# A change to a kernel

A Trainium2 kernel in raw Bass. Each change is traced through the code before it is run; then its result is given, and at the end why.

## The inputs

From the reference program:

~~~python
D_MODEL = 1024
BATCH = 1
SEQ = 512
DEPTH = 2
ATT_HEADS = 8
ATT_HEAD_DIM = 64
ATT_WIDTH = ATT_HEADS * ATT_HEAD_DIM
DILATED_PATTERNS = ((128, 1), (512, 4), (2048, 16))
ATT_BLOCK = 128
ROPE_THETA = 500000.0
ROPE_DIM = ATT_HEAD_DIM // 4
MLSTM_HEADS = 4
MLSTM_HEAD_DIM = 128
MLSTM_WIDTH = MLSTM_HEADS * MLSTM_HEAD_DIM
MLSTM_CHUNK = 64
CONV_WIDTH = 4
FORGET_BIAS = 3.0
D_FF = 4 * D_MODEL
NORM_EPS = 1e-6
COL_AQ = 0
COL_AK = COL_AQ + ATT_WIDTH
COL_AV = COL_AK + ATT_WIDTH
COL_MQ = COL_AV + ATT_WIDTH
COL_MK = COL_MQ + MLSTM_WIDTH
COL_MV = COL_MK + MLSTM_WIDTH
COL_MO = COL_MV + MLSTM_WIDTH
COL_MI = COL_MO + MLSTM_WIDTH
COL_MF = COL_MI + MLSTM_HEADS
COL_GA = COL_MF + MLSTM_HEADS
COL_GB = COL_GA + D_MODEL
D_IN = COL_GB + D_MODEL
DEPTH_2 = 1
SSD_HEADS = 16
SSD_HEAD_DIM = 64
SSD_INNER = SSD_HEADS * SSD_HEAD_DIM
SSD_GROUPS = 2
SSD_STATE = 128
SSD_CONV_DIM = SSD_INNER + 2 * SSD_GROUPS * SSD_STATE
SSD_CHUNK = 128
ATT_KV_HEADS = 2
IDX_HEADS = 4
def setup_inputs(seed=0):
    out = dict(first_inputs(seed))
    for name, value in second_inputs(seed + 1).items():
        if name != "x":
            out[name + "_2"] = value
    return out
def setup_inputs(seed=0):
    import zlib
    import numpy as np
    out = dict(_drawn_inputs(seed))
    spreads = {}
    factors = {'conv_b': 3.061}
    for name, (base, spread) in spreads.items():
        noise = np.random.default_rng([zlib.crc32(name.encode()), seed]).standard_normal(out[name].shape)
        drawn = base * np.exp(spread * noise) if base else spread * noise
        out[name] = jnp.asarray(drawn.astype(out[name].dtype))
    for name, factor in factors.items():
        out[name] = (out[name] * factor).astype(out[name].dtype)
    return out
~~~

## The kernel

This version passes the check below. Parts that the changes do not touch are left out, as marked.

~~~python
import math
from contextlib import ExitStack
import numpy as np
import concourse.bass as bass
from concourse import mybir
F32 = mybir.dt.float32
F32R = mybir.dt.float32r
I32 = mybir.dt.int32
ACT = mybir.ActivationFunctionType
ALU = mybir.AluOpType
AX = mybir.AxisListType
P = 128
T = 512
TT = T // P
D = 1024
KD = D // P
# ... lines 17 to 19 left out
SLOT = 2048
UC = SLOT // KD
UT = UC // P
ARENA = 25728
HEADS, HD = 8, 64
# ... lines 25 to 80 left out
    side, begin, budget = None, 0, 0
    def __init__(self, k, name, prev):
        self.k, self.name, self.prev, self.ends = k, name, prev, []
        self.base = dict(k.tallies.get(name, {}))
    def beside(self, side, begin, budget):
        self.side, self.begin, self.budget = side, begin, budget
# ... lines 87 to 95 left out
    def sem(self, name):
        key = f"{self.name}_{name}"
        if key not in self.k.named:
            self.k.named[key] = self.k.new_sem(key)
        return self.k.named[key]
    def at(self, name, n):
        return self.sem(name), n + self.base.get(name, 0)
# ... lines 103 to 116 left out
class Kern:
# ... lines 118 to 122 left out
    def at(self, name, off, cols, dt=F32, parts=P):
        assert off + cols <= self.arena_words, (name, off, cols)
        key = name, off, cols, dt, parts
        if key not in self.tiles:
            same = sum(1 for known in self.tiles if known[0] == name)
            self.tiles[key] = self.nc.alloc_sbuf_tensor_at(f"{name}_{same}" if same else name, [parts, cols], dt,
                                                           offset=self.arena + 4 * off)
        return self.tiles[key]
# ... lines 131 to 144 left out
    def hh(self, i):
        return self.hhi[:, i * T:(i + 1) * T]
    def hl(self, i):
        return self.hlo[:, i * T:(i + 1) * T]
    def stream_sems(self):
        self.landed = [self.new_sem(f"unit_landed_{i}") for i in range(2)]
        self.hi_done = self.new_sem("unit_hi_done")
        self.split = self.new_sem("unit_split")
        self.unit_used = self.new_sem("unit_used")
        self.units = 0
CHUNKS = SLOT // T
def wait_split(k, pe, u0, du=0, part=CHUNKS):
    pe.wait_ge(k.split, du * CHUNKS + (u0 * CHUNKS + part))
def parts(i, cols):
    return ((i + 1) * cols - 1) // T + 1
def units(k, n):
    k.units += n
    return k.units - n
def load_unit(k, sp, u0, du, src, cols):
    slot = k.slot(u0)
    if not (isinstance(du, int) and u0 + du < 2):
        sp.wait_ge(k.split, du * CHUNKS + (u0 - 1) * CHUNKS)
    n = src.shape[1]
    dst = k.wraw[:, slot * SLOT:slot * SLOT + n * cols].rearrange("p (k n) -> p k n", n=cols)
    sp.dma_start(dst, src).then_inc(k.landed[slot], 16)
def hi_unit(k, act, u0, du):
    slot = k.slot(u0)
    act.wait_ge(k.landed[slot], du * 8 + 16 * (u0 // 2 + 1))
    if not (isinstance(du, int) and u0 + du < 2):
# ... lines 174 to 183 stand in the diff
            .then_inc(k.split, 1)
    def one(slot, value):
        pool.wait_ge(k.hi_done, value)
        for a in range(slot * SLOT, (slot + 1) * SLOT, T):
            chunk(a)
    for c in range(CHUNKS):
        pool.wait_ge(k.hi_done, c + 1)
        chunk(c * T)
    one(1, 2 * CHUNKS)
    with pool.Fori(1, n // 2) as i:
        one(0, i * (2 * CHUNKS) + CHUNKS)
        one(1, i * (2 * CHUNKS) + 2 * CHUNKS)
    if n % 2:
        one(0, n * CHUNKS)
def fm_unit(k, pe, u0, kt, cols, xh, xl, outs, ready=None, done=None, between=None):
    a = k.slot(u0) * SLOT
    if ready:
        for i in range(kt):
            w = [slice(a + i * cols + c * P, a + i * cols + (c + 1) * P) for c in range(len(outs))]
            pe.wait_ge(*ready.at("hi", i + 1))
            for c, out in enumerate(outs):
                pe.matmul(out, k.whi[:, w[c]], xh(i), start=i == 0, stop=False, skip_group_check=True)
                pe.matmul(out, k.wlo[:, w[c]], xh(i), start=False, stop=False, skip_group_check=True)
            pe.wait_ge(*ready.at("lo", i + 1))
            for c, out in enumerate(outs):
                mm = pe.matmul(out, k.whi[:, w[c]], xl(i), start=False, stop=i == kt - 1, skip_group_check=True)
# ... lines 210 to 212 left out
    for c, out in enumerate(outs):
        for i in range(kt):
            w = slice(a + i * cols + c * P, a + i * cols + (c + 1) * P)
            pe.matmul(out, k.whi[:, w], xh(i), start=i == 0, stop=False)
            pe.matmul(out, k.whi[:, w], xl(i), start=False, stop=False)
# ... lines 218 to 223 left out
def fm_lead(k, pe, u, kt, cols, hand, outs, done):
    a = k.slot(u) * SLOT
    for i in range(kt):
# ... lines 227 to 229 left out
        for c, out in enumerate(outs):
            w = slice(a + i * cols + c * P, a + i * cols + (c + 1) * P)
            pe.matmul(out, k.whi[:, w], k.hh(i), start=i == 0, stop=False, skip_group_check=True)
            pe.matmul(out, k.wlo[:, w], k.hh(i), start=False, stop=False, skip_group_check=True)
    for c, out in enumerate(outs):
        for i in range(kt):
            w = slice(a + i * cols + c * P, a + i * cols + (c + 1) * P)
            if c == 0:
                pe.wait_ge(*hand.at("lo", i + 1))
            mm = pe.matmul(out, k.whi[:, w], k.hl(i), start=False, stop=i == kt - 1, skip_group_check=True)
# ... lines 240 to 242 left out
class Hand(Stage):
    ACC, SUMS, RSTD = 5, 6, 7
    def __init__(self, k, prev, tile, w, at, rstd, seed=KD - 1):
# ... lines 246 to 256 left out
    def x(self, t):
        return self.k.xT[:, t * T:(t + 1) * T]
    def hi(self, act, t):
        act.wait_ge(*self.tile(t))
        act.activation(self.k.hh(t), self.x(t), ACT.Copy, scale=self.w(t)).then_inc(self.sem("hi"), 1)
    def lo(self, dve, t):
        dve.wait_ge(*self.at("hi", t + 1))
        dve.scalar_tensor_tensor(self.k.hl(t), self.x(t), self.w(t), self.k.hh(t), ALU.mult, ALU.subtract)\
# ... lines 265 to 270 left out
        t, ps = self.order[n], self.k.ps[:, self.ACC, :]
# ... lines 272 to 299 left out
    def act(self, act):
# ... lines 301 to 305 left out
        act.activation(k.root[:, 0:TT], k.ps[:, self.SUMS, 0:TT], ACT.Sqrt, bias=k.eps[:, 0:1],
                       scale=1.0 / D).then_inc(self.sem("root"), 1)
# ... lines 308 to 310 left out
        act.activation(self.rstd, k.ps[:, self.RSTD, :], ACT.Copy).then_inc(self.sem("rstd"), 1)
    def diagonals(self, act, diag, cols, name):
        for i in range(TT):
            act.activation(diag[:, i * P:(i + 1) * P], self.k.const(C_ID), ACT.Copy, scale=cols[:, i:i + 1])\
# ... lines 315 to 319 left out
class TwoNorms(Hand):
# ... lines 321 to 330 left out
        t, ps = self.order[n], self.k.ps[:, self.ACC2, :]
# ... lines 332 to 356 left out
    def act(self, act):
# ... lines 358 to 362 left out
        act.activation(k.root[:, 0:TT], k.ps[:, self.SUMS, 0:TT], ACT.Sqrt, bias=k.eps[:, 0:1],
                       scale=1.0 / D).then_inc(self.sem("root"), 1)
        act.wait_ge(*self.at("first", 3))
        act.activation(self.root2, self.m2, ACT.Sqrt, bias=k.eps[:, 0:1], scale=1.0 / D)\
# ... lines 367 to 371 left out
        act.activation(self.rstd, k.ps[:, self.RSTD, :], ACT.Copy).then_inc(self.sem("rstd"), 1)
# ... lines 373 to 387 left out
        self.hand = hand
# ... lines 389 to 396 left out
class LastNorm(Hand):
# ... lines 398 to 404 left out
    def tile_act(self, act, t):
# ... lines 406 to 410 left out
        act.activation(self.x(t), self.x(t), ACT.Copy, scale=self.w(t)).then_inc(self.sem("hi"), 1)
    def tile_dve(self, dve, t):
        if t >= 2:
            self.add(dve, t - 1)
    def last_dve(self, dve):
        self.add(dve, KD - 1)
    def add(self, dve, t):
        dve.wait_ge(*self.at("squared", t + 1))
        if t > 1:
            dve.wait_ge(*self.at("added", t - 1))
        dve.tensor_tensor(self.acc, self.acc, self.sq[(t - 1) % self.SLOTS], ALU.add).then_inc(self.sem("added"), 1)
    def act(self, act):
        k = self.k
        act.activation(k.eps[:, 4:5], k.eps[:, 0:1], ACT.Sqrt)
        act.wait_ge(*self.at("sums", 1))
        act.activation(k.root[:, 0:TT], k.ps[:, self.SUMS, 0:TT], ACT.Sqrt, bias=k.eps[:, 0:1],
                       scale=1.0 / D).then_inc(self.sem("root"), 1)
class Job:
    def __init__(self, who, evac, c=None, tm=None, need=(), rows=P, post=None, move=None):
        self.who, self.evac, self.c, self.tm, self.need, self.rows, self.post = who, evac, c, tm, need, rows, post
        self.move, self.us = move, None
class Jobs(Stage):
    PIECE, LATER = 6, 4
    def __init__(self, k, name, prev, hand, before):
        super().__init__(k, name, prev)
        self.units, self.jobs, self.pieces = [], [], []
# ... lines 437 to 443 stand in the diff
        n = {f"bank{b}": (len(self.jobs) + 3 - b) // 4 for b in range(4)}
        return {**n, "job": self.early, "post": self.posts}
    def unit(self, src, kt, cols, xh, xl, jobs):
        u = units(self.k, 1)
        lead = not self.units
        short = not lead and self.words < SLOT
        self.words = kt * cols
        self.units.append((u, src, cols))
        for job in jobs:
            job.n, job.u, job.kt, job.cols, job.xh, job.xl = len(self.jobs), u, kt, cols, xh, xl
# ... lines 454 to 459 stand in the diff
            if job.post:
                self.posts += 1
            job.posts = self.posts
            if job.move:
                self.moves[len(self.units) - 1 + self.LATER] = job
            self.jobs.append(job)
            if lead:
                if job.last:
                    self.pieces.append(jobs)
                job.end = 1
                continue
            if job.c is not None:
                steps = [(job, None, i) for i in range(kt)]
                per = self.PIECE // 3
            else:
                steps = [(job, t, i) for t in range(job.tm[0], job.tm[1]) for i in range(kt)]
                per = self.PIECE * 2 // 3
            for a in range(0, len(steps), per):
                self.pieces.append(steps[a:a + per])
            job.end = len(self.pieces)
        return len(self.pieces)
    def wide(self, srcs, xh, xl, jobs):
        us = [units(self.k, 1) for _ in srcs]
        short = self.words < SLOT
        self.words = SLOT
        self.units += [(u, src, T) for u, src in zip(us, srcs)]
        for job in jobs:
# ... lines 487 to 491 left out
            self.jobs.append(job)
        half, per = KD // 2, self.PIECE // 3
        for n in range(2):
            for job in jobs:
                for a in range(n * half, (n + 1) * half, per):
                    self.pieces.append([(job, job.tm[0], i) for i in range(a, a + per)])
                job.end = len(self.pieces)
            if n == 0:
                self.marks.append((len(self.pieces), us[0]))
        return len(self.pieces)
    def wide_pe(self, pe, job, t, i):
# ... lines 503 to 505 left out
        a = k.slot(u) * SLOT + r * T
# ... lines 507 to 512 left out
        tok, w, out = slice(t * P, (t + 1) * P), slice(a, a + T), k.ps[:, b, :]
        pe.matmul(out, job.xh(i)[:, tok], k.whi[:, w], start=i == 0, stop=False, skip_group_check=True)
        pe.matmul(out, job.xl(i)[:, tok], k.whi[:, w], start=False, stop=False, skip_group_check=True)
        mm = pe.matmul(out, job.xh(i)[:, tok], k.wlo[:, w], start=False, stop=i == KD - 1, skip_group_check=True)
        if i == KD - 1:
            mm.then_inc(k.unit_used if job.last else self.sem("job"), 1)
# ... lines 519 to 528 left out
    def sp(self, sp):
        for n, (u, src, cols) in enumerate(self.units):
            if u:
                load_unit(self.k, sp, u, 0, src, cols)
            if n in self.moves:
                sp.wait_ge(*self.posted(self.moves[n]))
                self.moves[n].move(sp)
# ... lines 536 to 544 left out
    def lead_pe(self, pe, jobs):
        k = self.k
        for job in jobs:
            for s, v in job.need:
                pe.wait_ge(s, v)
        fm_lead(k, pe, jobs[0].u, jobs[0].kt, jobs[0].cols, self.hand, [k.ps[:, job.n, :] for job in jobs],
                [k.unit_used if job.last else self.sem("job") for job in jobs])
# ... lines 552 to 565 left out
    def step_pe(self, pe, job, t, i):
        k = self.k
        b, a = job.n % 4, k.slot(job.u) * SLOT + i * job.cols
        t0 = 0 if t is None else job.tm[0]
        if job.chunked and t in (None, t0) and i and parts(i, job.cols) > parts(i - 1, job.cols):
            wait_split(k, pe, job.u, part=parts(i, job.cols))
        if i == 0 and t in (None, t0):
# ... lines 573 to 575 left out
            for s, v in job.need:
                pe.wait_ge(s, v)
        if t is None:
            w = slice(a + job.c * P, a + job.c * P + job.rows)
            out, ops = k.ps[0:job.rows, b, :], [(k.whi[:, w], job.xh(i)), (k.whi[:, w], job.xl(i)),
# ... lines 581 to 583 left out
        else:
            _, t1, off, width, pitch = job.tm
            w = slice(a + off, a + off + width)
            tok = slice(t * P, (t + 1) * P)
            out = k.ps[:, b, (t - t0) * pitch:(t - t0) * pitch + width]
            ops = [(job.xh(i)[:, tok], k.whi[:, w]), (job.xl(i)[:, tok], k.whi[:, w]),
# ... lines 590 to 595 left out
            mm.then_inc(k.unit_used if job.last else self.sem("job"), 1)
# ... lines 597 to 619 left out
    def __init__(self, k, name, prev, jobs, upto=None, ends=None):
# ... lines 621 to 629 left out
class Rope(Stage):
    UNITS = 4
    def __init__(self, k, name, prev, qk, swapped):
        super().__init__(k, name, prev)
        self.qk, self.swapped = qk, swapped
        self.ends = [self.at("turned", self.UNITS)]
    def tally(self):
        return {"swapped": 64 * self.UNITS, "cos": self.UNITS, "sin": self.UNITS, "turned": self.UNITS}
    def move(self, j):
        half, w = ROPE_DIM // 2, slice(2 * j * T, (2 * j + 2) * T)
# ... lines 640 to 648 left out
    def dve(self, dve):
        k = self.k
        self.join(dve)
        both = lambda x: x.unsqueeze(1).broadcast_to([P, 2, T])
        for j in range(self.UNITS):
            self.side_out("dve", dve, 3 * j, 3 * self.UNITS)
            scale = -HD ** -0.5 if j < self.UNITS // 2 else 1.0
            w = slice(2 * j * T, (2 * j + 2) * T)
# ... lines 657 to 659 left out
            dve.scalar_tensor_tensor(tiles, tiles, scale, both(k.cos[:, :]), ALU.mult, ALU.mult)\
               .then_inc(self.sem("cos"), 1)
            self.side_out("dve", dve, 3 * j + 1, 3 * self.UNITS)
            dve.scalar_tensor_tensor(swapped, swapped, scale, both(k.sin[:, :]), ALU.mult, ALU.mult)\
# ... lines 664 to 667 left out
            dve.tensor_tensor(tiles, tiles, swapped, ALU.add).then_inc(self.sem("turned"), 1)
# ... lines 669 to 671 left out
class Attention(Stage):
    def __init__(self, k, name, prev, q, kk, v, mask, scr, ns, yhi, ylo, bias=None):
# ... lines 674 to 688 left out
    def tally(self):
        return {**{name: 2 * self.N for name in ("masked", "exp", "probs", "turned", "copied")},
# ... lines 691 to 695 left out
    def pe(self, pe):
        k = self.k
        self.join(pe)
        for n in range(self.N + 3):
# ... lines 700 to 709 left out
            if p is not None:
                pe.wait_ge(*self.at("copied", 2 * (n - 2)))
# ... lines 712 to 722 left out
            if 0 <= m < self.N:
                for j in range(2):
                    pe.wait_ge(*self.at("probs", 2 * m + j + 1))
                    if 2 * m + j:
                        pe.wait_ge(*self.at("copied", 2 * m + j))
# ... lines 728 to 730 left out
                    tr.then_inc(self.sem("turned"), 1)
# ... lines 732 to 765 left out
    def act(self, act):
        k = self.k
        self.join(act)
        for n in range(self.N + 3):
            self.side_out("act", act, 3 * n, self.steps)
            if n < self.N:
                w = (n % TT + 1) * P
                for j in range(2):
                    c = 2 * n + j
                    act.wait_ge(*self.at("masked", c + 1))
                    if n >= TT:
                        act.wait_ge(*self.at("turned", c - 2 * TT + 1))
                    act.activation(self.probs(n, j), self.ns[:, j * T:j * T + w],
                                   ACT.Exp, bias=self.stat[:, c:c + 1], scale=-1.0,
                                   accum_out=self.stat[:, 32 + c:33 + c]).then_inc(self.sem("exp"), 1)
            p = self.ended(n - 3)
            if p is not None:
                act.wait_ge(*self.at("values", p + 1))
                more = {"bias": self.bias(p)} if self.bias else {}
                act.activation(self.tile(self.yhi, p), k.ps[:, 7, :], ACT.Identity if self.bias else ACT.Copy,
                               **more).then_inc(self.sem("hi"), 1)
            m = n - 2
            if 0 <= m < self.N:
                p, i = divmod(m, TT)
                for j in range(2):
                    act.wait_ge(*self.at("turned", 2 * m + j + 1))
# ... lines 792 to 795 left out
                    act.activation(dst[:, :, 0:P],
                                   k.ps[:, 6, 0:(i + 1) * P].rearrange("p (b q) -> p b q", q=P),
                                   ACT.Copy).then_inc(self.sem("copied"), 1)
class Conv(Stage):
# ... lines 800 to 810 left out
        job = self.jobs[t]
        return self.side.posted(job) if job.post else self.side.read(job)
    def act(self, act):
        k = self.k
        self.join(act)
        for p in range(0, self.tiles + self.ahead, 2):
            if p < self.tiles:
                self.side.emit_out("act", act, self.jobs[p + 1].end)
            for t in range(p, min(p + 2, self.tiles)):
                act.wait_ge(*self.ready(t))
                act.activation(self.dst[:, t * T:(t + 1) * T], self.tap(t, 0), ACT.Identity,
                               bias=k.col(self.bcol + t), scale=k.col(self.wcol + t))\
# ... lines 823 to 851 left out
    def __init__(self, k, name, prev, tmp, out, w, pre, also=None):
# ... lines 853 to 897 left out
class Turn(Stage):
# ... lines 899 to 902 left out
    def tally(self):
        return {"turned": 1, "cols": 1}
    def pe(self, pe):
        k, p, n = self.k, slice(self.p0, self.p0 + self.n), self.n
# ... lines 907 to 910 left out
        tr.then_inc(self.sem("turned"), 1)
    def dve(self, dve):
        self.join(dve)
        dve.wait_ge(*self.at("turned", 1))
# ... lines 915 to 967 left out
class Mlstm(Stage):
# ... lines 969 to 1120 left out
    def act(self, act):
        k = self.k
        self.join(act)
        for n in range(MH * TT):
# ... lines 1125 to 1128 left out
            act.activation(e, e, ACT.Exp, scale=-1.0).then_inc(self.sem("decay"), 1)
        self.side_out("act", act, MH * (TT + 1), self.steps)
        act.wait_ge(*self.at("ssq", MH))
        act.activation(k.stat[:, 32:48], k.stat[:, 16:32], ACT.Sqrt, bias=k.eps[:, 0:1], scale=1.0 / MD)\
           .then_inc(self.sem("root"), 1)
        for h in range(MH):
            self.side_out("act", act, MH * (TT + 1) + 3 + h, self.steps)
            act.wait_ge(*self.at("yt", h + 1))
            act.activation(self.yhi[:, h * T:(h + 1) * T], self.yt[:, h * T:(h + 1) * T], ACT.Copy)\
               .then_inc(self.sem("hi"), 1)
# ... lines 1139 to 1149 left out
class Branches(Jobs):
# ... lines 1151 to 1157 left out
    def gate(self, wgate, half, bias=None, free=()):
        k = self.k
        self.gates = []
        for j in range(2):
            jobs = []
            for t in range(2 * j, 2 * j + 2):
# ... lines 1164 to 1169 left out
                def post(act, g=g, t=t):
                    more = {} if bias is None else {"bias": bias(4 * half + t)}
                    return act.activation(g, g, ACT.Tanh, scale=0.5, **more)
                jobs.append(Job("dve", evac, c=t % 2, post=post))
            at = self.unit(wgate(half * 512 + j * UC), KD, UC, k.hh, k.hl, jobs)
            self.gates += jobs
        return at
    def up(self, wup, kt, y, half, add, need=(), free=()):
# ... lines 1178 to 1180 left out
        for j in range(nup):
            jobs = []
            for c in range(w // P):
# ... lines 1184 to 1198 left out
                jobs.append(Job("dve", evac, c=c, need=need if t == 0 else ()))
# ... lines 1200 to 1202 left out
class Split(Stage):
    def __init__(self, k, name, prev, x, hi, lo, upto, tile, part=None):
        super().__init__(k, name, prev)
        self.x, self.hi, self.lo, self.upto, self.tile = x, hi, lo, upto, tile
# ... lines 1207 to 1212 left out
    def act(self, act):
        for t in range(self.t0, self.upto):
            s, v = self.tile(t)
            act.wait_ge(s, v)
            act.activation(self.hi[:, t * T:(t + 1) * T], self.x[:, t * T:(t + 1) * T], ACT.Copy)\
               .then_inc(self.sem("hi"), 1)
# ... lines 1219 to 1225 left out
class OutProj(Stage):
# ... lines 1227 to 1258 left out
        self.hand.ahead = self.u0 + 6
    def dve(self, dve):
        k = self.k
        for j in range(4):
            for c in range(2 * j, 2 * j + 2):
# ... lines 1264 to 1267 left out
                x = k.xT[:, c * T:(c + 1) * T]
# ... lines 1269 to 1280 left out
class Up(Stage):
# ... lines 1282 to 1296 left out
    def pe(self, pe):
        k = self.k
        def unit(j, du):
# ... lines 1300 to 1311 left out
            fm_unit(k, pe, self.u0 + j, KD, UC, k.hh, k.hl, outs, between=between).then_inc(k.unit_used, 1)
# ... lines 1313 to 1317 left out
    def out(self, x, j, du):
        w = UT * T
        return x[:, bass.ds(du * w + j * w, w)]
    def act(self, act):
        k = self.k
        def unit(j, du):
            w = UT * T
# ... lines 1325 to 1333 left out
            act.activation(self.out(self.fhi, j, du), f, ACT.Copy).then_inc(self.sem("hi"), 1)
# ... lines 1335 to 1339 left out
    def dve(self, dve):
        k = self.k
        self.join(dve)
        rstd = self.rstd.unsqueeze(1).broadcast_to([P, UT, T])
        def unit(j, du):
            w = UT * T
# ... lines 1346 to 1360 left out
class Glu(Stage):
# ... lines 1362 to 1377 left out
    def pe(self, pe):
        k = self.k
        def pair(i):
            first = isinstance(i, int)
            for j in range(2):
# ... lines 1383 to 1392 left out
                fm_unit(k, pe, self.u0 + j, KD, UC, k.hh, k.hl, outs,
# ... lines 1394 to 1397 left out
    def act(self, act):
        k = self.k
        def pair(i):
# ... lines 1401 to 1406 left out
            act.activation(self.tiles(self.fhi, i), self.f, ACT.Copy).then_inc(self.sem("hi"), 1)
        self.pairs(act, pair)
    def dve(self, dve):
        k = self.k
        self.join(dve)
        rstd = self.rstd.unsqueeze(1).broadcast_to([P, UT, T])
# ... lines 1413 to 1431 left out
class Down(Stage):
    hand = None
# ... lines 1434 to 1450 left out
    def pe(self, pe):
        k = self.k
        def unit(j, du, first=False, last=False):
            a = k.slot(self.u0 + j) * SLOT
            wait_split(k, pe, self.u0 + j, du)
            pe.wait_ge(*self.up.at("lo", du + (j + 1)))
            for n, c in enumerate((4, 5, 6, 7, 0, 1, 2, 3) if first else range(KD)):
# ... lines 1458 to 1460 left out
                for i in range(2):
                    w = slice(a + i * D + c * P, a + i * D + (c + 1) * P)
                    x = bass.ds(du * (2 * T) + (j * 2 + i) * T, T)
                    pe.matmul(k.ps[:, c, :], k.whi[:, w], self.fhi[:, x], start=first and i == 0,
                              stop=False, skip_group_check=True)
                    pe.matmul(k.ps[:, c, :], k.whi[:, w], self.flo[:, x], start=False, stop=False,
# ... lines 1467 to 1499 left out
    def dve(self, dve):
        k = self.k
        for c in range(KD):
# ... lines 1503 to 1506 left out
            x = k.xT[:, c * T:(c + 1) * T]
# ... lines 1508 to 1512 left out
class Params(Stage):
# ... lines 1514 to 1519 left out
    def turn_norm(self, pe):
        k = self.k
        pe.transpose(k.ps[:, 7, 0:KD], self.nrow[0:KD, :], k.const(C_ID)[0:KD, 0:KD])\
          .then_inc(self.sem("turned"), 1)
    def norm_dve(self, dve):
        k = self.k
        dve.wait_ge(*self.at("turned", 1))
        dve.tensor_copy(k.first[:, :], k.ps[:, 7, 0:KD]).then_inc(self.sem("cols"), 1)
    def turn(self, pe):
# ... lines 1529 to 1533 left out
        tr.then_inc(self.sem("turned"), 1)
    def dve(self, dve):
        k = self.k
        dve.wait_ge(*self.at("turned", 2))
# ... lines 1538 to 1548 left out
class Loads(Stage):
    def __init__(self, k, name, prev, params, angles, table, units):
        super().__init__(k, name, prev)
        self.params, self.angles, self.table, self.units = params, angles, table, units
    def sp(self, sp):
        k, p = self.k, self.params
# ... lines 1555 to 1561 left out
        sp.dma_start(k.cst[:, C_QK:C_INV], self.table[:, C_QK:C_INV]).then_inc(self.sem("table"), 16)
class Spread(Stage):
    def __init__(self, k, name, prev, bcasts):
        super().__init__(k, name, prev)
        self.bcasts = bcasts
        self.ends = [self.at("landed", 16 * len(bcasts))]
    def tally(self):
        return {"landed": 16 * len(self.bcasts)}
    def act(self, act):
        for dst, src in self.bcasts:
            act.dma_start(dst, src).then_inc(self.sem("landed"), 16)
class Fill(Stage):
    def __init__(self, k, name, prev, fills):
        super().__init__(k, name, prev)
        self.fills = fills
        self.ends = [self.at("filled", len(fills))]
    def tally(self):
        return {"filled": len(self.fills)}
    def dve(self, dve):
        self.join(dve)
        for ap, value in self.fills:
            dve.memset(ap, value).then_inc(self.sem("filled"), 1)
class Setup(Stage):
    def __init__(self, k, name, prev, x, params, loads):
        super().__init__(k, name, prev)
        self.x, self.params, self.loads = x, params, loads
# ... lines 1588 to 1594 stand in the diff
        self.params.turn_norm(pe)
        for t in range(TT):
            pe.wait_ge(*self.at(f"x{t}", 16))
            for c in range(KD):
                if t == 0 and c == KD - 1:
                    pe.wait_ge(*self.params.at("cols", 1))
                tr = pe.transpose(k.ps[:, c, t * P:(t + 1) * P],
                                  self.xtm[:, t * D + c * P:t * D + (c + 1) * P], k.const(C_ID))
                if t == TT - 1:
                    tr.then_inc(self.sem("turned"), 1)
    def act(self, act):
        k = self.k
# ... lines 1607 to 1619 stand in the diff
        self.hand.ahead = 2
    def dve(self, dve):
        k = self.k
# ... lines 1623 to 1632 stand in the diff
        for n in range(KD - 1):
            self.hand.add(dve, n)
class Angles(Stage):
    def __init__(self, k, name, prev, positions, table, at):
        super().__init__(k, name, prev)
        self.positions, self.table = positions, table
        self.posi = k.at("setup_positions", at[0], T, I32)
        self.w = [k.at(f"setup_w{i}", a, T) for i, a in enumerate(at[1:])]
        self.ends = [self.at("step", 16)]
    def loads(self, sp):
        sp.dma_start(self.k.cst[:, C_INV:C_END], self.table[:, C_INV:C_END]).then_inc(self.sem("pos"), 16)
        sp.dma_start(self.posi[:, :], self.positions.broadcast_to([P, T])).then_inc(self.sem("pos"), 16)
    def first(self, dve):
        k = self.k
        step = self.sem("step")
        dve.wait_ge(*self.at("pos", 32))
        pos, ang, rs, _ = (w[:, :] for w in self.w)
        dve.tensor_copy(pos, self.posi[:, :]).then_inc(step, 1)
        dve.wait_ge(step, 1)
        dve.tensor_scalar(ang, pos, k.cst[:, C_INV:C_INV + 1], None, ALU.mult).then_inc(step, 1)
        dve.wait_ge(step, 2)
        self.reduced(dve, rs, 0.0, 0.0, 2)
    def dve(self, dve):
        dve.wait_ge(*self.at("step", 9))
        self.reduced(dve, self.w[3][:, :], 0.25, math.pi / 2, 9)
    def reduced(self, dve, out, turn, shift, done):
# ... lines 1659 to 1662 left out
        hi = 6.28125
# ... lines 1664 to 1753 left out
class SsdPrep(Stage):
# ... lines 1755 to 1759 left out
    def pe(self, pe):
        k = self.k
        self.join(pe)
        for c in range(10):
# ... lines 1764 to 1769 left out
            tr.then_inc(self.sem("turned"), 1)
            self.side_pe(pe, c, self.STEPS)
        pe.wait_ge(*self.conv.at("silu", 12))
        for g in range(SG):
            for t in range(TT):
                a = slice((8 + g) * T + t * P, (8 + g) * T + (t + 1) * P)
                b = slice((10 + g) * T + t * P, (10 + g) * T + (t + 1) * P)
# ... lines 1777 to 1783 left out
    def act(self, act):
        k = self.k
        self.join(act)
        for c in range(0, 10, 2):
            self.side_out("act", act, c, self.STEPS)
            act.wait_ge(*self.at("turned", c + 1))
            act.activation(self.tm(c), k.ps[:, 4, :].rearrange("p (t f) -> p t f", t=TT), ACT.Copy)\
               .then_inc(self.sem("tm_act"), 1)
    def dve(self, dve):
        k = self.k
        self.join(dve)
        for c in range(1, 10, 2):
            self.side_out("dve", dve, c, self.STEPS)
            dve.wait_ge(*self.at("turned", c + 1))
# ... lines 1798 to 1805 left out
class Ssd(Stage):
# ... lines 1807 to 1863 left out
        bank = lambda b: k.ps[:, b:b + 2, :].rearrange("p b (h d) -> p (b h) d", d=SHD)
# ... lines 1865 to 1937 left out
    def act(self, act):
# ... lines 1939 to 1954 left out
        act.activation(k.stat[:, 4:8], k.stat[:, 0:4], ACT.Sqrt, bias=k.eps[:, 0:1], scale=1.0 / D)\
           .then_inc(self.sem("root"), 1)
        self.side_out("act", act, self.STEPS, self.STEPS)
class SsdOut(Stage):
# ... lines 1959 to 1962 left out
    def tally(self):
        return {"turned": KD, "hi": KD, "lo": KD}
    def pe(self, pe):
        k = self.k
        self.join(pe)
        for c in range(KD):
# ... lines 1969 to 1973 left out
            tr.then_inc(self.sem("turned"), 1)
            self.side_pe(pe, c, KD)
    def act(self, act):
        k = self.k
        self.join(act)
        for c in range(KD):
            if c % 2 == 0:
                self.side_out("act", act, c, KD)
            act.wait_ge(*self.at("turned", c + 1))
            act.activation(self.yhi[:, c * T:(c + 1) * T], k.ps[:, 4 + c % 4, :], ACT.Copy,
                           scale=k.col(self.wcol + c)).then_inc(self.sem("hi"), 1)
# ... lines 1985 to 1994 left out
class PoolMix(Stage):
# ... lines 1996 to 2011 left out
    def act(self, act):
# ... lines 2013 to 2015 left out
        for g in range(len(WINDOWS)):
            self.side_out("act", act, g, 5)
            act.wait_ge(*self.at("mixed", g + 1))
            act.activation(self.yhi[:, g * T:(g + 1) * T], k.ps[:, 4 + g, :], ACT.Copy,
                           scale=k.col(self.scol + g)).then_inc(self.sem("hi"), 1)
# ... lines 2021 to 2056 left out
class Dup(Stage):
    def __init__(self, k, name, prev, pairs):
        super().__init__(k, name, prev)
        self.pairs = pairs
        self.ends = [self.at("copied", 16 * len(pairs))]
    def act(self, act):
        self.join(act)
        for dst, src in self.pairs:
            act.dma_start(dst, src).then_inc(self.sem("copied"), 16)
class Select(Stage):
# ... lines 2067 to 2072 left out
    def pe(self, pe):
        k = self.k
        self.join(pe)
        for n in range((TT - 1) * IH):
# ... lines 2077 to 2079 left out
            r = slice(h % 2 * HD, (h % 2 + 1) * HD)
# ... lines 2081 to 2140 left out
class Store(Stage):
# ... lines 2142 to 2145 left out
    def pe(self, pe):
        k = self.k
        for t in range(TT):
            for c in range(KD):
# ... lines 2150 to 2155 left out
                tr = pe.transpose(k.ps[:, 2 * t + c // 4, c % 4 * P:(c % 4 + 1) * P],
                                  k.xT[:, c * T + t * P:c * T + (t + 1) * P], k.const(C_ID))
                if c % 4 == 3:
                    tr.then_inc(self.sem("turned"), 1)
# ... lines 2160 to 2163 left out
    def act(self, act):
        k = self.k
        self.join(act)
        for t in range(TT):
            act.wait_ge(*self.at("turned", 2 * t + 1))
            act.activation(self.half(t, 0), k.ps[:, 2 * t, :], ACT.Copy, scale=k.rtok[:, t:t + 1])\
               .then_inc(self.sem("low"), 1)
    def dve(self, dve):
        k = self.k
        self.join(dve)
        for t in range(TT):
            dve.wait_ge(*self.at("turned", 2 * t + 2))
# ... lines 2176 to 2216 left out
def adder(k, st):
    def add(cls, *a, prev=None, **kw):
        stage = cls(k, *a[:1], st[-1:] if prev is None else prev, *a[1:], **kw)
        stage.settle()
        st.append(stage)
        return stage
    return add
def first_steps(k, A, table, st):
    sets = []
    for l in range(DEPTH + 1):
# ... lines 2227 to 2239 left out
        sets.append((rows, k.pall[:, l * NPC:(l + 1) * NPC]))
    angles = Angles(k, "angles", [], A["positions"], table, (4096, 4608, 5120, 8224, 8736))
    params = Params(k, "all_params", sets, rows_of(A["norm_mix_w"], 0, 0, KD), 19008)
    loads = Loads(k, "loads", [], params, angles, table, [(weight(A["w_in"], 0, 0, D, AQ, UC), UC)])
    setup = Setup(k, "setup", [], A["x"], params, loads)
    params.free = setup.tile(KD - 1)
    st += [loads, setup]
    return setup, angles, params
def norm_col(k, l, c):
    return lambda t: k.col(l * NPC + c + t)
def first_layer(k, l, A, st, before, setup, angles, params):
# ... lines 2251 to 2261 left out
    mv = k.at("mv", o_mv, TT * MH * (MD + 1))
    mo = k.at("mo", o_mo, 4 * T)
    cv = k.at("conv_in", o_cv, 8 * (T + CONV - 1))
    mqk = k.at("conv_out", o_qk, 8 * T)
    vb = k.at("token_bias", o_vb, 520)
    rstd = k.at("rstd", 25184, T)[:, :]
    tmp = k.at("softplus_tmp", o_scr, 512)
    k.gr = k.at("gate_rows", o_scr + Mlstm.H_AT, 3 * T)
    k.gm = k.at("gate_maxima", o_mo + 2 * T, T)
    swapped = k.at("rope_swapped", o_ya, 8 * T)
    if l == 0:
        setup.swapped, setup.angles = swapped[:, :], angles
    ya = [k.at(f"ya_{p}", o_ya + i * 2048, 2048, F32R) for i, p in enumerate(("hi", "lo"))]
    yb = [k.at(f"yb_{p}", o_qk + i * 2048, 2048, F32R) for i, p in enumerate(("hi", "lo"))]
    before.hand = hand = Hand(k, [before], before.tile, norm_col(k, l, NMIX) if l else lambda t: k.first[:, t:t + 1],
                              20480, rstd)
    hand.settle()
    st += [hand] if l else [params, hand]
    spread = add(Spread, "spread", [(vb[:, a:a + n], A["b_in"][l:l + 1, c:c + n].broadcast_to([P, n]))
                                        for a, c, n in ((0, MV, 512), (512, MI, 8))])
    mv4 = mv[:, :].rearrange("p (t h d) -> p t h d", h=MH, d=MD + 1)
    cv3 = cv[:, :].rearrange("p (t w) -> p t w", w=T + CONV - 1)
    fill = add(Fill, "fill", [(mv[:, :].rearrange("p (g d) -> p g d", d=MD + 1)[:, :, MD:MD + 1], 1.0),
                              (cv3[:, :, 0:CONV - 1], 0.0)] + ([(swapped[:, :], 0.0)] if l else []), prev=[])
    w_in = A["w_in"]
# ... lines 2287 to 2293 stand in the diff
        def evac(dve, bank):
            for s, n in waits:
                dve.wait_ge(s, n)
            return dve.tensor_tensor(dst, k.ps[:, bank, :], rstd, ALU.mult)
        return Job("dve", evac, c=c % UT, post=post)
    def biased(dst, c, bcol, move=None):
        job = scaled(dst, c, lambda act: act.activation(dst, dst, ACT.Identity, bias=k.col(c0 + bcol)))
        job.move = move
        return job
    def wide(c0, job):
        return side.wide([weight(w_in, l, r, D // 2, c0, T) for r in (0, D // 2)], k.hh, k.hl,
                         [job(t) for t in range(TT)])
    def att_values(t):
        return Job("dve", lambda dve, bank: dve.tensor_scalar(
            v[:, t * T:(t + 1) * T], k.ps[:, bank, :], k.rtok[:, t:t + 1], None, ALU.mult), tm=(t, t + 1, 0, T, T))
    def conv_in(t):
        a = t * (T + CONV - 1) + CONV - 1
        return biased(cv[:, a:a + T], t, B1 + 12 + t)
    def values(t):
        def evac(dve, bank):
            for sem, n in spread.ends:
                dve.wait_ge(sem, n)
            return dve.scalar_tensor_tensor(
                mv4[:, t, :, 0:MD], k.ps[:, bank, :].rearrange("p (h d) -> p h d", d=MD), k.rtok[:, t:t + 1],
                vb[:, 0:T].rearrange("p (h d) -> p h d", d=MD), ALU.mult, ALU.add)
        return Job("dve", evac, tm=(t, t + 1, 0, T, T))
    def out_gate(t, waits=()):
        dst = mo[:, t * T:(t + 1) * T]
        return scaled(dst, t, lambda act: act.activation(
            dst, dst, ACT.Tanh, scale=0.5, bias=k.hbias[:, l * 20 + t:l * 20 + t + 1]), waits)
# ... lines 2324 to 2335 left out
    side.hooks = {1: [params.turn], 4: [hand.sums], 8: [hand.spread]} if l == 0 else \
# ... lines 2337 to 2351 left out
    def up(n, half, need, free):
        w, y = (("w_proj_att", ya), ("w_proj_mlstm", yb))[n]
        side.up(lambda c, cols: weight(A[w], l, 0, 512, c, cols), 4, (tiles(y[0]), tiles(y[1])), half, n > 0,
                need=need, free=free)
    if l == 0:
        st.append(angles)
    st.append(side)
    rest = add(Rest, "to_gates", side, gates_at + BESIDE1["turn"], gates_at, prev=[])
    at = gates_at + BESIDE1["turn"]
    if l == 0:
        rotary = Rotary(k, "rotary", [angles], angles)
        st.append(rotary)
# ... lines 2364 to 2368 left out
    at = forget.beside(side, at, BESIDE1["forget"])
    gates = add(Gates, "decay", spf, g8, k.maxima[l:l + 1, :])
    at = gates.beside(side, at, BESIDE1["gates"])
    rest = add(Rest, "to_rope", side, max(at, qkv_at), qk_at, prev=[])
    rope.prev = [rest, setup, rotary] if l == 0 else [rest]
    rope.settle()
    st.append(rope)
    at = rope.beside(side, max(at, qkv_at), BESIDE1["rope"])
# ... lines 2377 to 2381 left out
    at = att.beside(side, at, BESIDE1["att"])
# ... lines 2383 to 2385 left out
    st.append(conv)
    at = conv.beside(side, at, BESIDE1["conv"])
# ... lines 2388 to 2401 left out
    st.append(mlstm)
    at = mlstm.beside(side, at, BESIDE1["mlstm"])
# ... lines 2404 to 2410 left out
    proj.hand = hand = Hand(k, [proj], proj.tile, norm_col(k, l, NMLP), o_cv, rstd, seed=2)
    hand.settle()
    st.append(hand)
    f = [k.at(f"ff_{p}", i * 8192, 8192, F32R) for i, p in enumerate(("hi", "lo"))]
    scr = [k.at(f"ff_{p}", 16384 + i * 2048, 2048) for i, p in enumerate(("relu", "square"))]
    before = proj
    for half in range(2):
# ... lines 2418 to 2420 left out
        st.append(up)
        before = add(Down, "down", up, lambda j, i, half=half: weight(
            A["w_ff2"], l, i * 256 + (half * DFF // 2 + j * 256), 256, 0, D), 8, *f)
    return before
def second_layer(k, A, out, st, before):
# ... lines 2426 to 2442 left out
    s, at = {}, 0
# ... lines 2444 to 2451 left out
    before.hand = hand = TwoNorms(k, [before], before.tile, lambda t: k.fw[:, t:t + 1],
                                  lambda t: k.col(c0 + S_FIN1 + t), lambda t: k.fw[:, KD + t:KD + t + 1], 20480, rstd)
# ... lines 2454 to 2457 left out
    st.append(hand)
# ... lines 2459 to 2475 left out
    side = Branches(k, "side", hand, before, g, merged)
    def plain(c0, cols, jobs):
        return side.unit(weight(w_in, l, 0, D, c0, cols), KD, cols, k.hh, k.hl, jobs)
    def silu_z(j, t):
        return Job("act", lambda act, bank: act.activation(
            sz[:, t * D + j * T:t * D + (j + 1) * T], k.ps[:, bank, :], ACT.Silu, scale=k.rtok[:, t:t + 1]),
            tm=(t, t + 1, 0, T, T))
    def scaled(dve, dst, bank, p=slice(0, P), scale=1.0):
        return dve.scalar_tensor_tensor(dst, k.ps[p, bank, :], scale, rstd[p], ALU.mult, ALU.mult)
    def copy(dst, c, scale=1.0):
        return Job("dve", lambda dve, bank: scaled(dve, dst, bank, scale=scale), c=c)
    def k_out(dve, bank):
        scaled(dve, kd[0][0:HD, :], bank, slice(0, HD))
        return scaled(dve, kd[1][HD:P, :], bank, slice(HD, P))
# ... lines 2490 to 2493 left out
    def keys_out(dve, bank):
        scaled(dve, kd[0][HD:HD + IH, :], bank, slice(HD, HD + IH), IH ** -0.5 * HD ** -0.5)
        return scaled(dve, ki[0:HD, :], bank, slice(0, HD))
    def dt_out(dve, cols):
        for sem, n in spread.ends:
# ... lines 2499 to 2503 left out
    def xbc_unit(j):
        plain(XBC2 + j * UC, UC, [copy(xbc3[:, t, CONV - 1:], t % UT) for t in (2 * j, 2 * j + 1)])
        xbc_jobs.extend(side.jobs[-2:])
    def z_units(j):
        side.wide([weight(w_in, l, r, D // 2, Z2 + j * T, T) for r in (0, D // 2)], k.hh, k.hl,
# ... lines 2509 to 2512 left out
    dt_at = plain(DT2, SH, [Job("dve", lambda dve, bank: scaled(dve, dt_rows[0:SH, :], bank, slice(0, SH)),
# ... lines 2514 to 2522 left out
    side.hooks = {4: [hand.sums], 8: [hand.spread]}
# ... lines 2524 to 2529 left out
    st.append(side)
    at = dt_at + BESIDE2["turn"]
# ... lines 2532 to 2534 left out
        for sem, n in spread.ends:
# ... lines 2536 to 2538 left out
    at = dt.beside(side, at, BESIDE2["dt"])
    first = FirstNorm(k, hand)
    st.append(first)
    decay = add(DtPrep, "decay", rows, s, prev=[dt, first, Keys([dt.at("exp", 2)])])
    at = decay.beside(side, at, BESIDE2["decay"])
    conv = add(Conv, "conv", xbc, c, 12, c0 + S_CW, c0 + S_CB, xbc_jobs, 1, prev=[fill])
    at = conv.beside(side, at, BESIDE2["conv"])
    prep = add(SsdPrep, "prep", conv, c, xs, bt, cb, prev=[decay])
    assert xbc_jobs[-1].end <= at < z_at
    at = prep.beside(side, at, z_at - at)
    both = Dup(k, "dup_keys", [Keys(keys)], [(ki[HD:P, :], ki[0:HD, :])])
    both.settle()
    ssd = add(Ssd, "ssd", c, xs, bt, cb, rows, s, sz, o_scr, z_jobs, both, prev=[prep, decay])
    at = ssd.beside(side, z_at, BESIDE2["ssd"])
# ... lines 2553 to 2555 left out
    at = ssd_out.beside(side, at, q_at + 2 * UT * KD // 2 - at)
# ... lines 2557 to 2559 left out
    def branch(b, w, kt, y, need):
        for half in range(2):
            gate(b, half)
            at = up(b, w, kt, y, half, need)
# ... lines 2564 to 2566 left out
    def up(b, w, kt, y, half, need):
        return side.up(lambda c, n: weight(A[w], l, 0, kt * P, c, n), kt, (tiles(y[0]), tiles(y[1])), half, b > 0,
                       need=need.ends if half == 0 else (), free=ssd_out.ends)
# ... lines 2570 to 2574 left out
    at = sel.beside(side, at, BESIDE2["select"])
# ... lines 2576 to 2582 left out
    at = att.beside(side, ssd_at, BESIDE2["att"])
# ... lines 2584 to 2587 left out
    at = pool.beside(side, max(at, u_at), BESIDE2["pool"])
# ... lines 2589 to 2597 left out
    proj.hand = hand = Hand(k, [proj], proj.tile, norm_col(k, DEPTH, S_N2), 0, k.sin[:, :], seed=2)
    hand.settle()
    st.append(hand)
# ... lines 2601 to 2604 left out
    st.append(up)
    down = add(Down, "down", up, lambda j, i: weight(A["w_ffn_out_2"], l, i * 256 + j * 256, 256, 0, D), 11, *f)
    down.hand = norm = LastNorm(k, [down], down.tile, norm_col(k, DEPTH, S_FIN2), 22528)
    st.append(norm)
    add(Store, "store", norm, out)
def program(nc, A, table, out):
    with ExitStack() as ctx:
# ... lines 2612 to 2615 left out
        k.whi, k.wlo = k.keep("w_hi", 2 * SLOT, F32R), k.keep("w_lo", 2 * SLOT, F32R)
        k.xT = k.keep("xT", KD * T)
        k.wraw = k.keep("w_raw", 2 * SLOT)
# ... lines 2619 to 2630 left out
        k.ps = ctx.enter_context(nc.psum_tensor("ps", [P, 8, 512], F32))
# ... lines 2632 to 2634 left out
        setup, angles, params = first_steps(k, A, table, st)
        x = setup
        for l in range(DEPTH):
            x = first_layer(k, l, A, st, x, setup, angles, params)
# ... lines 2639 to 2645 left out
def kernel(**inputs):
# ... lines 2647 to 2655 left out
    table = nc.dram_tensor("constants_table", (P, C_END), F32, kind="ExternalInput").ap()
# ... lines 2657 to 2660 left out
~~~

## The check

Each version is built for the chip and then run in the instruction-level simulator with its race detector on. The run must end, and the outputs must be finite and agree with the reference within bounds. A version can fail by a data race, a semaphore race, a deadlock, NaN or inf, wrong values, a read of memory that it has not written, or a refusal by the build. The simulator fills memory that was never written with NaN and refuses most reads of bytes that still belong to an earlier tile.

## Change 1, to the kernel above

~~~diff
--- before.py
+++ after.py
@@ -174,10 +174,10 @@
         act.wait_ge(k.unit_used, du + (u0 - 1))
     act.activation(k.whi[:, slot * SLOT:(slot + 1) * SLOT], k.wraw[:, slot * SLOT:(slot + 1) * SLOT],
                    ACT.Copy).then_inc(k.hi_done, CHUNKS)
-def hi_first(k, act):
+def hi_first(k, act, c):
     act.wait_ge(k.landed[0], 16)
-    for a in range(0, SLOT, T):
-        act.activation(k.whi[:, a:a + T], k.wraw[:, a:a + T], ACT.Copy).then_inc(k.hi_done, 1)
+    w = slice(c * T, (c + 1) * T)
+    act.activation(k.whi[:, w], k.wraw[:, w], ACT.Copy).then_inc(k.hi_done, 1)
 def lo_units(k, pool, n):
     def chunk(a):
         pool.tensor_tensor(k.wlo[:, a:a + T], k.wraw[:, a:a + T], k.whi[:, a:a + T], ALU.subtract)\
@@ -437,7 +437,7 @@
         self.pos = {"pe": 0, "act": 0, "dve": 0}
         self.joined = set()
         self.early = self.posts = 0
-        self.moves = {}
+        self.moves, self.shared = {}, 0
         self.marks, self.marked = [], 0
         self.hand, self.before, self.hooks = hand, before, {}
     def tally(self):
@@ -454,6 +454,8 @@
             job.last, job.lead, job.chunked = job is jobs[-1], lead, short and job is jobs[0]
             if job.n < 4:
                 job.need = [*job.need, self.before.tile(job.n)]
+            if job.n < self.shared:
+                job.need.append(self.hand.at("hi", job.n + 1))
             if not job.last:
                 self.early += 1
             job.early = self.early
@@ -1588,7 +1590,7 @@
         self.xtm = k.at("setup_x", 0, TT * D)
         self.ends = [loads.at("table", 16)]
     def tile(self, t):
-        return self.at("fm_dve" if t % 2 else "fm_act", t // 2 + 1)
+        return self.at("copied", t + 1)
     def pe(self, pe):
         k = self.k
         pe.wait_ge(*self.loads.at("identity", 32))
@@ -1607,13 +1609,12 @@
         for t in range(TT):
             act.dma_start(self.xtm[:, t * D:(t + 1) * D], self.x[0, t * P:(t + 1) * P, :])\
                .then_inc(self.sem(f"x{t}"), 16)
-        hi_first(k, act)
         act.wait_ge(*self.params.at("cols", 1))
-        for c in range(0, KD, 2):
+        for c in range(KD):
             act.wait_ge(*self.at("turned", c + 1))
-            act.activation(k.xT[:, c * T:(c + 1) * T], k.ps[:, c, :], ACT.Copy).then_inc(self.sem("fm_act"), 1)
-            self.hand.hi(act, c)
-            self.hand.hi(act, c + 1)
+            act.activation(k.hh(c), k.ps[:, c, :], ACT.Copy, scale=self.hand.w(c)).then_inc(self.hand.sem("hi"), 1)
+            if c % 2:
+                hi_first(k, act, c // 2)
         hi_unit(k, act, 1, 0)
         for t in range(KD):
             self.hand.square(act, t)
@@ -1623,10 +1624,11 @@
         dve.memset(k.eps[:, :], EPS)
         dve.memset(self.swapped, 0.0)
         self.params.norm_dve(dve)
-        for c in range(1, KD, 2):
-            dve.wait_ge(*self.at("turned", c + 1))
-            dve.tensor_copy(k.xT[:, c * T:(c + 1) * T], k.ps[:, c, :]).then_inc(self.sem("fm_dve"), 1)
+        for c in range(KD):
+            dve.wait_ge(*self.hand.at("hi", c + 1))
+            dve.tensor_copy(k.xT[:, c * T:(c + 1) * T], k.ps[:, c, :]).then_inc(self.sem("copied"), 1)
         dve.wait_ge(*self.params.at("cols", 1))
+        dve.wait_ge(*self.at("copied", KD))
         for t in range(KD):
             self.hand.lo(dve, t)
         self.angles.first(dve)
@@ -2287,7 +2289,7 @@
     g, merged = k.at("gate", o_scr + Mlstm.SCRATCH, 4 * T), k.at("merged", o_cv, 8 * T)
     side = Branches(k, "side", hand, before, g, merged)
     if l == 0:
-        side.prev = [hand, params]
+        side.prev, side.shared = [hand, params], UT
     def plain(c0, cols, jobs):
         return side.unit(weight(w_in, l, 0, D, c0, cols), KD, cols, k.hh, k.hl, jobs)
     def scaled(dst, c, post=None, waits=()):
~~~

### Trace

1. The diff, in order.
 - `hi_first` now copies one chunk `c` of `wraw` to `whi`, incrementing `hi_done` by 1.
 - `Jobs` gains `shared`, 0 by default. `unit` adds a wait on hand `hi` for jobs with `n < shared`.
 - `Setup.tile(t)` becomes `copied`, value t+1.
 - `Setup.act` writes `k.hh(c)` straight from PSUM bank c with scale `hand.w(c)`. It increments hand `hi` and calls `hi_first` after odd c.
 - `Setup.dve` copies all eight banks to `xT`, each after `hi`, and waits for `copied` 8 before `lo`.
 - `side.shared` is `UT` for layer 0.

2. `hi_first`: SLOT is 2048 and T is 512, so CHUNKS is 4. The calls come at c = 1, 3, 5, 7 with arguments 0, 1, 2, 3, giving slices 0:512, 512:1024, 1024:1536 and 1536:2048. `hi_done` ends at 4. The pool waits `pool.wait_ge(k.hi_done, c + 1)` for 1 to 4 in that order. The next increment is `hi_unit(k, act, 1, 0)`, taking it to 8, which `one(1, 2 * CHUNKS)` expects. All of these come from the same engine in chunk order. `landed[0]` is waited for at 16 on each call. The count and coverage agree with the old loop.

3. Is the scale operand written before act uses it? `hand.w(c)` for layer 0 is `k.first[:, t:t + 1]`, written by `norm_dve` with `cols` 1. Act keeps `act.wait_ge(*self.params.at("cols", 1))` before the loop. On DVE, `norm_dve` stands before the copy loop, and its `turned` 1 comes from `turn_norm`, the first PE transpose. PE waits for `cols` only before its write of bank 7 at t=0, c=7. No wait points back to act, so this part cannot lock.

4. PSUM order, first trip: PE finishes bank 0 with setup `turned` 1. Act reads bank 0 and raises hi to 1. DVE waits for hi 1, reads bank 0 and raises `copied` to 1. Middle trip: at c=4 act needs `turned` 5 and DVE needs hi 5. Last: c=7, turned 8, hi 8, copied 8. Can act and DVE meet on one bank? The Trainium skill's PSUM page says that even two reads from different engines on the same bank and quadrant collide. Here DVE starts on a bank only after the increment attached to act's read of it. While DVE reads bank c, act may be on a later bank, which is separate. PE's last writes go to banks whose `turned` has not yet come. No collision arises in this loop.

5. PE reuse of the banks: the lead unit has UT = 2 jobs, n = 0 and 1, in banks 0 and 1. Their needs are `copied` 1 and 2, plus hi 1 and 2. `fm_lead` is entered after those needs in `lead_pe`. Jobs 2 and 3 need `copied` 3 and 4, and `copied` n+1 already implies hi n+1 because DVE waited for it. The list assignment for `n < 4` runs before `job.need.append`, so the append meets a list, also when the default was a tuple. `shared` is set before any `plain` call adds a job. `hand.settle()` comes earlier, and the semaphore base for the first hand is 0.

6. Values: `hh` was `ACT.Copy` of x times w from `xT`; it is now the same product with the same fp32 number taken from PSUM. The output buffer is unchanged. ScalarE may read PSUM and write SBUF, and a [P, 1] scale was used before. `lo` computes x*w - hh from `xT` and waits for hi t+1.

7. Does `lo` read `xT` before DVE's own copy has landed? The Trainium skill's vector page says that the DRAIN does not make a same-engine read after write safe. The added `dve.wait_ge(*self.at("copied", KD))` orders all eight copies before the first `lo`. Every increment of that semaphore is from DVE, so the value 8 means all eight.

8. Does act read `xT` without waiting? The old act loop called `self.hand.hi(act, c)`, whose `act.wait_ge(*self.tile(t))` made act wait for every tile, including the odd ones that DVE wrote. That wait leaves with the call. Act later runs `self.hand.square(act, t)`, which by its use reads x(t). Between them stands only `hi_unit`, which waits for `landed[1]` and not for DVE. So the order of the square after `copied` t+1 has to come from inside `square`, whose lines are left out. If it waits for its tile or for `lo`, it is ordered; if not, act reads `xT` while DVE's write is unordered with it. The printed lines do not settle this.

9. Bank 5, `ACC`: `add` takes `k.ps[:, self.ACC, :]` on DVE, after DVE's own copies and the wait for `copied` 8. Whether a square is written straight to bank 5 is left out too. If so, it needs the DVE read of that bank to be over, the same hidden order as in step 8. Banks 6 and 7, used for the sums and rstd, follow the DVE adds and hence all copies.

10. Other readers of `Setup.tile`: `params.free = setup.tile(KD - 1)` is now `copied` 8, which implies that act and DVE are both done with bank 7. Later readers of `xT` through `before.tile` get DVE's completion, the only writer of `xT` in this stage. The old `fm_act` and `fm_dve` names have no remaining user in the printed lines.

11. Could a cycle arise from interleaving the weight copies? Act at c=1 waits for `landed[0]`, whose load needs nothing from act. PE's lead needs hi and split values that act and pool produce without PE beyond `turned`. DVE needs only hi. Nothing loops back.

12. Weighing: counts, banks, the scale and the DVE self-read close on printed lines. The riskiest new access is act's square of `xT`, now written wholly by DVE, whose old wait in `hi` is gone from act's path. The rest of the change carries explicit waits for each hazard it creates, but this one depends on a wait inside `square`. No printed line proves a fault. The forecast leans narrowly to a pass, with a data race on `xT` as the main alternative.

Verdict before the run: it passes the check (chance of passing: 54 in 100).

### Result

The version passed the check. It also gave the right result on a Trainium2 chip.

## Why change 1 passed

A near version failed with a data race:

~~~text
PsumBankConflict: PSUM bank conflict (core 0): Activation READ(ps) and the earlier DVE READ(ps) both use PSUM bank 0, partitions 0-31, and nothing orders them: the earlier instruction is DVE instruction #4 and engine Activation is only synchronized with DVE instructions through #3.
Prior Instruction I-3004 : DVE TensorCopy wait:S[setup_turned]>=1 out=[dt.float32@xT_53_set:[[4096, 128], [1, 512]]] in=[dt.float32@ps_set:[[4096, 128], [1, 512]]]  update:S[setup_copied]++1
[cut]
~~~

From that version to this one:

~~~diff
--- before.py
+++ after.py
@@ -1626,5 +1626,5 @@
         self.params.norm_dve(dve)
         for c in range(KD):
-            dve.wait_ge(*self.at("turned", c + 1))
+            dve.wait_ge(*self.hand.at("hi", c + 1))
             dve.tensor_copy(k.xT[:, c * T:(c + 1) * T], k.ps[:, c, :]).then_inc(self.sem("copied"), 1)
         dve.wait_ge(*self.params.at("cols", 1))
~~~

The easiest place to break was the PSUM read that act and DVE now share. In the kernel before the change, act copied the even banks and DVE the odd ones, so each bank had one reader. Now both engines read all eight banks: act for `k.hh(c)`, DVE for `xT`.

The Trainium skill's PSUM page says that two engines on one bank and quadrant collide, reads against reads included. `dve.wait_ge(*self.hand.at("hi", c + 1))` prevents this. The increment of `hi` is attached to act's read of bank c, so DVE starts on bank c only after that read completes, while act may be at a later bank.

The near version waited for `turned` c+1, the same event act waits for, so both reads could start together. Its message names this pair: Activation READ and DVE READ of bank 0, with the DVE TensorCopy under `S[setup_turned]>=1`. Act was synchronized with DVE only through #3. Counting two memsets and the copy in `norm_dve`, #3 is likely that copy, tied by `cols` 1; the bank 0 copy is #4.

The simulator passed this version, and it gave the right result on a chip.

The trace in hindsight. The forecast was right. Step 4 decided it: it found the shared bank reads and closed them with DVE's wait for `hi`, the line that the near version lacks.

Step 11 is false in "DVE needs only hi": in `Setup.dve` it also waits, among others, for params' `turned` 1, `cols` 1 and `copied` 8. None of its waits adds a cycle, so its end stands.

Steps 8 and 9 rested on left-out lines, the body of `square` and of the bank 5 work, as did step 5's base of 0 for the first hand. The pass reports no race on `xT` or bank 5 there; which unseen wait gives that order stays unprinted.

Step 12 ranked act's read of `xT` as riskiest; the near run shows the bank reads as the tested risk.

To carry over. When a change lets a second engine read a PSUM bank that one engine read before, check that something orders the second reader after the first reader's read, such as a wait on an increment attached to the first reader's instruction, and not only the producer's event both share.
